# A change to a kernel

A Trainium2 kernel in raw Bass. Each change is traced through the code before it is run; then its result is given, and at the end why.

## The inputs

From the reference program:

~~~python
D_MODEL = 1024
BATCH = 1
SEQ = 256
DEPTH = 1
ATT_HEADS = 8
ATT_HEAD_DIM = 64
ATT_WIDTH = ATT_HEADS * ATT_HEAD_DIM
MOBA_BLOCK = 256
MOBA_TOPK = 3
MOBA_QBLOCK = 16
ROPE_THETA = 10000.0
HGRN_HEADS = 4
HGRN_KEY_DIM = 128
HGRN_VAL_DIM = 128
HGRN_FDIM = HGRN_HEADS * HGRN_KEY_DIM
HGRN_VDIM = HGRN_HEADS * HGRN_VAL_DIM
HGRN_CHUNK = 64
N_EXPERTS = 32
TOP_K = 4
D_EXPERT = 1024
SWIGLU_LIMIT = 7.0
SWIGLU_ALPHA = 1.702
MOE_BLOCK = 128
RMS_EPS = 1e-6
NEG = -1e30
IN_WIDTHS = [ATT_WIDTH, ATT_WIDTH, ATT_WIDTH,
             HGRN_FDIM, HGRN_FDIM, HGRN_VDIM, HGRN_VDIM,
             D_MODEL, D_MODEL]
D_IN = sum(IN_WIDTHS)
IN_SPLITS = list(np.cumsum(IN_WIDTHS)[:-1].tolist())
kernel_name = 'hybrid_moba_hgrn2_moe_block'
_drawn_inputs = setup_inputs
def setup_inputs(seed: int = 0) -> dict:
    key = jax.random.key(seed)
    ks = jax.random.split(key, 16)
    f32 = jnp.float32
    nrm = lambda k, shape, s: jax.random.normal(k, shape, f32) * s
    return {
        'x': jax.random.normal(ks[0], (BATCH, SEQ, D_MODEL), f32),
        'norm1_w': 1.0 + nrm(ks[1], (DEPTH, D_MODEL), 0.02),
        'w_in': nrm(ks[2], (DEPTH, D_MODEL, D_IN), D_MODEL ** -0.5),
        'moba_up': nrm(ks[3], (DEPTH, ATT_WIDTH, D_MODEL), ATT_WIDTH ** -0.5),
        'hgrn_lb_logits': nrm(ks[4], (DEPTH + 1, HGRN_FDIM), 0.1),
        'hgrn_norm_w': 1.0 + nrm(ks[5], (DEPTH, HGRN_VDIM), 0.02),
        'hgrn_up': nrm(ks[6], (DEPTH, HGRN_VDIM, D_MODEL), HGRN_VDIM ** -0.5),
        'w_out': nrm(ks[7], (DEPTH, D_MODEL, D_MODEL), D_MODEL ** -0.5),
        'norm2_w': 1.0 + nrm(ks[8], (DEPTH, D_MODEL), 0.02),
        'router_w': nrm(ks[9], (DEPTH, D_MODEL, N_EXPERTS), D_MODEL ** -0.5),
        'router_b': nrm(ks[10], (DEPTH, N_EXPERTS), 0.01),
        'w_gate_up': nrm(ks[11], (DEPTH, N_EXPERTS, D_MODEL, 2 * D_EXPERT), D_MODEL ** -0.5),
        'b_gate_up': nrm(ks[12], (DEPTH, N_EXPERTS, 2 * D_EXPERT), 0.01),
        'w_down': nrm(ks[13], (DEPTH, N_EXPERTS, D_EXPERT, D_MODEL), D_EXPERT ** -0.5),
        'b_down': nrm(ks[14], (DEPTH, N_EXPERTS, D_MODEL), 0.01),
        'final_norm_w': 1.0 + nrm(ks[15], (D_MODEL,), 0.02),
    }
def setup_inputs(seed=0):
    import zlib
    import numpy as np
    out = dict(_drawn_inputs(seed))
    spreads = {}
    factors = {'hgrn_lb_logits': 3.13,
     'hgrn_norm_w': 2.697,
     'b_gate_up': 8.0,
     'b_down': 8.0,
     'final_norm_w': 2.867}
    for name, (base, spread) in spreads.items():
        noise = np.random.default_rng([zlib.crc32(name.encode()), seed]).standard_normal(out[name].shape)
        drawn = base * np.exp(spread * noise) if base else spread * noise
        out[name] = __import__('jax').numpy.asarray(drawn.astype(out[name].dtype))
    for name, factor in factors.items():
        out[name] = (out[name] * factor).astype(out[name].dtype)
    return out
~~~

## The kernel

This version passes the check below. Parts that the changes do not touch are left out, as marked.

~~~python
import concourse.bass as bass
from concourse import mybir
from contextlib import ExitStack
F32 = mybir.dt.float32
F32R = mybir.dt.float32r
I32 = mybir.dt.int32
ALU = mybir.AluOpType
ACT = mybir.ActivationFunctionType
AX = mybir.AxisListType
P = 128
T = 256
TT = T // P
D = 1024
KD = D // P
HEADS, DH = 8, 64
GH, GK = 4, 128
CHUNK = 64
E = 32
# ... lines 19 to 26 left out
SLOTS = 11
PAIRS = E // 2
SCALE = DH ** -0.5
# ... lines 30 to 82 left out
class Steps:
    def __init__(self, eng, own):
        self.eng, self.own, self.count, self.last = eng, own, {}, None
    def did(self, ins, sem=None, by=1):
        sem = self.own if sem is None else sem
        key = sem.name
        self.count[key] = self.count.get(key, 0) + by
        ins.then_inc(sem, by)
        self.last = (sem, self.count[key])
    def settle(self):
        self.eng.wait_ge(*self.last)
def hybrid_block(nc, A, out):
    ctx = ExitStack()
    with ctx:
        def sb(name, shape, dt=F32):
            return ctx.enter_context(nc.sbuf_tensor(name, shape, dt))
        def sem(name):
            return ctx.enter_context(nc.semaphore(name))
# ... lines 101 to 128 left out
        XN = B[:, 0:TT * D].rearrange("p (t d) -> p t d", t=TT)
        M = sb("M", [P, 12 * 1024])
        S = sb("S", [P, 8, 4096])
        X = sb("X", [P, TT, D])
# ... lines 133 to 135 left out
        SMALL = sb("SMALL", [P, 672])
        ident, ucum = CST[:, 0:128], CST[:, 128:256]
        iota = CST[:, 256:256 + CAP]
        rowtab = CST[:, 320:320 + 2 * E].rearrange("p (g e) -> p g e", g=2)
# ... lines 140 to 143 left out
        SF = S[:].rearrange("p s n -> p (s n)")
        wr8 = [S[:, 8 - RING + s, :].rearrange("p (k n) -> p k n", k=KD) for s in range(RING)]
        wr4 = [S[:, 8 - RING + s, :].rearrange("p (k n) -> p k n", k=4) for s in range(RING)]
# ... lines 147 to 170 left out
        SELT = sb("SELT", [P, T])
        RW = SELT[:].rearrange("p (k e) -> p k e", k=KD)
        RB = SMALL[:, 640:640 + E]
        bias_raw = mpage(6)
        DN_B = mpage(6)[0:E, :]
        FW = mpage(6)
        squares_junk = mpage(7)[:, 512:1024]
        hTe = mpage(0).rearrange("p (k s) -> p k s", k=KD)
        Y = mpage(1)
        gate, up = mpage(2)[:, 0:512], mpage(2)[:, 512:1024]
        sg, act = mpage(3)[:, 0:512], mpage(3)[:, 512:1024]
        OUT = mpage(2, 2).rearrange("p (t d) -> p t d", t=TT)
        out_junk = mpage(4)[:, 0:512]
        actT = [mpage(4)[:, 512 * b:512 * b + 512].rearrange("p (c s) -> p c s", c=4) for b in range(2)]
        selT = SELT[:]
        sel = mpage(7)[:, 0:256].rearrange("p (t s) -> p t s", t=TT)
        selw = mpage(7)[:, 256:512].rearrange("p (t s) -> p t s", t=TT)
        wT = mpage(7)[0:E, 512:768]
        EXTRA = sb("EXTRA", [P, 4096])
        slots = [S[:, s, :] for s in range(8)] + [mpage(8, 4), EXTRA[:], B[:]]
# ... lines 191 to 195 left out
        ss, rstd, eps = SMALL[:, 0:2], SMALL[:, 2:4], SMALL[:, 4:5]
# ... lines 197 to 204 left out
        ssp = SMALL[:, 111:115].rearrange("p (t n) -> p t n", t=TT)
        ssb = SMALL[:, 115:117]
# ... lines 207 to 223 left out
        PS = [ctx.enter_context(nc.psum_tensor(f"PS{b}", [P, 512], F32)) for b in range(BANKS)]
        acc = [[PS[2 * t + n] for n in range(2)] for t in range(TT)]
        gu = [PS[4], PS[5]]
        gath, multi = PS[6], PS[7]
# ... lines 228 to 233 left out
        moe_small_loaded, bias_loaded, fw_loaded = sem("moe_small_loaded"), sem("bias_loaded"), sem("fw_loaded")
# ... lines 235 to 237 left out
        act_step, dve_step, pool_step = sem("act_step"), sem("dve_step"), sem("pool_step")
# ... lines 239 to 246 left out
        dx_ready, dx_exp, mix_step = sem("dx_ready"), sem("dx_exp"), sem("mix_step")
        round_moved, fin_step = sem("round_moved"), sem("fin_step")
        smax_ready, exp_ready, prob_ready = sem("smax_ready"), sem("exp_ready"), sem("prob_ready")
        osq_ready, rms_ready, sig_ready, yb_ready, mix_ready = (
            sem(n) for n in ("osq_ready", "rms_ready", "sig_ready", "yb_ready", "mix_ready"))
        root2_ready, rstd2_ready, xn2_ready = sem("root2_ready"), sem("rstd2_ready"), sem("xn2_ready")
# ... lines 253 to 260 stand in the diff
        hT_hi_ready, hT_lo_ready = sem("hT_hi_ready"), sem("hT_lo_ready")
        mix_hi_ready, mix_lo_ready = sem("mix_hi_ready"), sem("mix_lo_ready")
# ... lines 263 to 269 stand in the diff
        gath_filled, hTe_ready = sem("gath_filled"), sem("hTe_ready")
        gu_filled, gu_drained = sem("gu_filled"), sem("gu_drained")
        gate_ready, sigm_ready, act_ready = sem("gate_ready"), sem("sigm_ready"), sem("act_ready")
        up_ready = sem("up_ready")
        actT_filled, actT_ready = sem("actT_filled"), sem("actT_ready")
        y_filled, y_ready, moe_done = sem("y_filled"), sem("y_ready"), sem("moe_done")
# ... lines 276 to 290 left out
        wdn = A["w_down"].rearrange("l e (h p c) n -> (l e) h p (c n)", p=P, c=4)
        gu_slot = [w.rearrange("p (k n) -> p k n", k=2) for w in slots]
        dn_slot = [w.rearrange("p (k n) -> p k n", k=4) for w in slots]
        def ring(j, m):
            return (12 * j + m) % SLOTS, (12 * j + m) // SLOTS
        PER_ROUND = [(6 * E - 1 - n) // SLOTS + 1 for n in range(SLOTS)]
        def slot_src(e, m):
            src = wgu[e + m // 4, m % 4] if m < 8 else wdn[e + (m - 8) // 2, m % 2]
# ... lines 299 to 306 left out
        def _(sp):
            for tt in range(TT):
                sp.dma_start(X[:, tt, :], A["x"][0, tt * P:(tt + 1) * P, :]).then_inc(x_loaded[tt], 16)
            sp.dma_start(CST[:, 0:128], A["cst"][:, 0:128]).then_inc(ident_loaded, 16)
            def load(e, j, m):
                slot = ring(j, m)[0]
                sp.dma_start(slots[slot], slot_src(e, m)).then_inc(slot_loaded[slot], 16)
            for n, what in enumerate(LOADS):
                if what == GB1:
                    load(0, 0, 9)
                if what == "mu":
                    filled(sp, "kT1")
                    load(0, 0, 0)
                if what == "wo0":
                    filled(sp, "ya1")
                    load(0, 0, 1)
                if what == "wo1":
                    load(0, 0, 10)
                    sp.wait_ge(yb_ready, 1)
                    load(0, 0, 3)
                if n >= RING:
                    filled(sp, last_unit[LOADS[n - RING]])
                s = n % RING
                dst = wr4[s] if what in ("mu", "hu") else wr8[s]
                if n == 0:
                    sp.dma_start(dst[:, :, 0:256], load_src[what][:, :, 0:256]).then_inc(first_loaded, 16)
                    sp.dma_start(dst[:, :, 256:512], load_src[what][:, :, 256:512]).then_inc(w_loaded[s], 16)
                else:
                    sp.dma_start(dst, load_src[what]).then_inc(w_loaded[s], 16)
                if n == 1:
                    sp.dma_start(CST[:, 128:512], A["cst"][:, 128:512]).then_inc(cst_loaded, 16)
                    sp.dma_start(FRONT, A["cst"][:, 512:]).then_inc(cst_loaded, 16)
                    sp.dma_start(MSK, A["lmask"].rearrange("p (m t) -> p m t", t=CHUNK)).then_inc(lmask_loaded, 16)
            filled(sp, "hu3")
            load(0, 0, 5)
            sp.wait_ge(mix_ready, 1)
            load(0, 0, 8)
            filled(sp, "wo10")
            for m in (2, 6):
                load(0, 0, m)
            filled(sp, "wo11")
            for m in (4, 7):
                load(0, 0, m)
            def used(p, m):
                if m >= 8 and m % 2:
                    sp.wait_ge(y_filled, p * 2 + (m - 8) // 2 + 1)
                elif m % 4 == 3:
                    sp.wait_ge(gu_filled, (p * 2 + m // 4) * 2 + 2)
                else:
                    sp.wait_ge(weights_used, p * 8 + (m - m // 4 if m < 8 else 6 + (m - 8) // 2) + 1)
            def load_pair(p, e, j, stop=12):
                for m in range(stop):
                    used(p + (m - SLOTS) // 12, (m - SLOTS) % 12)
                    load(e, j, m)
            used(0, 0)
            load(0, 0, 11)
# ... lines 363 to 374 stand in the diff
                with sp.Fori(1, ROUNDS) as r:
                    with sp.If(most > r * CAP):
                        for m in range(12):
                            if m < SLOTS:
                                n = PER_ROUND[m] * SLOTS - SLOTS + m
                                used(r * PAIRS + (n // 12 - PAIRS), n % 12)
                            else:
                                used(r * PAIRS, m - SLOTS)
# ... lines 383 to 389 stand in the diff
            sp.wait_ge(out_stored, 16 * 2 * TT)
        @block.gpsimd
        def _(pool):
            st = Steps(pool, pool_step)
            st.did(nc.gpsimd.memset(reset, 1.0))
            st.settle()
# ... lines 396 to 398 left out
            for raw, units, done in ((qraw, "qa", q_roped), (kraw, "ka", k_roped)):
                for tt in range(TT):
# ... lines 401 to 404 left out
                    cs = rcos[:, tt, :].unsqueeze(1).to_broadcast([P, HEADS, 32])
                    sn = rsin[:, tt, :].unsqueeze(1).to_broadcast([P, HEADS, 32])
                    st.settle()
                    for f in range(2):
                        nc.gpsimd.tensor_tensor(t1[:, :, f, :], r4[:, :, f, :], cs, ALU.mult)
# ... lines 410 to 413 left out
                    st.did(nc.gpsimd.tensor_tensor(r4[:, :, 1, :], t1[:, :, 1, :], t2[:, :, 1, :], ALU.add), done)
# ... lines 415 to 418 left out
        def _(se):
            st = Steps(se, act_step)
# ... lines 421 to 425 left out
            def root(dst, src, scale):
                return nc.scalar.activation(dst, src, ACT.Sqrt, bias=eps, scale=scale)
            se.wait_ge(eps_ready, 1)
            st.did(nc.scalar.activation(ssb[:, 0:1], eps, ACT.Sqrt))
            for tt in range(TT):
                se.wait_ge(x_loaded[tt], 16)
                st.did(nc.scalar.activation(XN[:, tt, :], X[:, tt, :], ACT.Square, accum_out=ss[:, tt:tt + 1]))
                st.settle()
                st.did(root(rroot[:, tt:tt + 1], ss[:, tt:tt + 1], 1.0 / D), root_ready)
# ... lines 435 to 447 left out
            for tt in range(TT):
                filled(se, f"xT{tt}1")
                for a in range(4):
                    ins = nc.scalar.activation(HT1[:, 4 + a, P * tt:P * tt + P], bank(f"xT{tt}1")[:, P * a:P * a + P],
                                               ACT.Copy, scale=n1w[:, 4 + a:5 + a])
# ... lines 453 to 471 left out
            def decays(n):
# ... lines 473 to 477 left out
                nc.scalar.activation(d4[:, :, 0, :], d4[:, :, 0, :], ACT.Exp, scale=-1.0)
# ... lines 479 to 517 left out
            def exps(h):
                se.wait_ge(smax_ready, h + 1)
                s = SM[:, h % 4, :]
                nc.scalar.activation(s[:, 0:128], s[:, 0:128], ACT.Exp, bias=nmx[:, 2 * h:2 * h + 1], scale=SCALE,
                                     accum_out=rsum[:, 2 * h:2 * h + 1])
                st.did(nc.scalar.activation(s[:, 128:384], s[:, 128:384], ACT.Exp, bias=nmx[:, 2 * h + 1:2 * h + 2],
                                            scale=SCALE, accum_out=rsum[:, 2 * h + 1:2 * h + 2]), exp_ready)
# ... lines 525 to 533 left out
            for j in range(2):
                filled(se, f"o{j}")
                nc.scalar.activation(sq[:, 512 * j:512 * j + 512], bank(f"o{j}")[:], ACT.Square).then_inc(osq_ready, 1)
# ... lines 537 to 556 left out
            for dst, src in ((RW, A["router_w"].rearrange("l (k p) e -> p (l k) e", p=P)),
                             (RB, A["router_b"].to_broadcast([P, E]))):
# ... lines 559 to 589 left out
            for x in range(4):
                se.dma_start(bias_raw[E * x:E * x + E, :], b_gu[x % 2]).then_inc(bias_loaded, 16)
            def squares(tt, n):
                c = slice(512 * n, 512 * n + 512)
                wait_drained(se, f"wo{tt}{n}")
                st.did(nc.scalar.activation(squares_junk, X[:, tt, c], ACT.Square, accum_out=ssp[:, tt, n:n + 1]))
                st.settle()
                if n == 0:
                    st.did(nc.scalar.activation(ssb[:, tt:tt + 1], ssp[:, tt, 0:1], ACT.Identity, bias=eps, scale=1.0 / D))
                else:
                    st.did(nc.scalar.activation(rroot[:, tt:tt + 1], ssp[:, tt, 1:2], ACT.Sqrt,
                                                bias=ssb[:, tt:tt + 1], scale=1.0 / D), root2_ready)
# ... lines 602 to 613 left out
            for tt in range(TT):
                st.did(nc.scalar.activation(cum[:, tt, :], lg[:, tt, :], ACT.Exp, bias=nm4[:, tt:tt + 1]), lgexp_ready)
            st.settle()
            nc.scalar.copy(nm4, nm4).then_inc(y_ready, 1)
            se.wait_ge(bias_ready, 1)
            se.dma_start(DN_B, A["b_down"][0]).then_inc(moe_small_loaded, 16)
            def expert(i, b):
                for half in range(2):
                    se.wait_ge(gate_ready, 2 * i + half + 1)
                    c = slice(256 * half, 256 * half + 256)
                    nc.scalar.activation(sg[:, c], gate[:, c], ACT.Sigmoid, scale=ALPHA).then_inc(sigm_ready, 1)
            def drain_y(i, b):
                se.wait_ge(y_filled, i + 1)
                rows = slice(64 * b, 64 * b + 64)
                nc.scalar.copy(Y[rows, 0:512], multi[0:64, :])
                nc.scalar.copy(Y[rows, 512:1024], multi[64:128, :]).then_inc(y_ready, 1)
            def pair(p, last=False):
                expert(p * 2, 0)
                se.wait_ge(selT_filled, p + 1)
                nc.scalar.copy(selT, gath[:, 0:T]).then_inc(selT_drained, 1)
# ... lines 634 to 640 stand in the diff
            se.wait_ge(rounds_ready, 1)
            most = se.value_load(CMI[0:1, 0:1], min_val=0, max_val=T)
            with se.Fori(0, E // 2 - 1) as p:
                pair(p)
            se.dma_start(FW, A["final_norm_w"].unsqueeze(0).to_broadcast([P, D])).then_inc(fw_loaded, 16)
            pair(E // 2 - 1, last=True)
            with se.If(most > CAP):
                with se.Fori(1, ROUNDS) as r:
                    with se.If(most > r * CAP):
                        with se.Fori(0, E // 2) as p:
                            pair(r * (E // 2) + p)
            nc.scalar.activation(ssb[:, 0:1], eps, ACT.Sqrt)
# ... lines 653 to 675 stand in the diff
            v = nc.vector
            def drain(name, ins):
                st.did(ins, drained_by["dve"])
            st.did(v.memset(eps, EPS), eps_ready)
            def unit_norm(tt):
                ve.wait_ge(root_ready, tt + 1)
                st.did(v.reciprocal(rstd[:, tt:tt + 1], rroot[:, tt:tt + 1]))
                st.settle()
                st.did(v.tensor_scalar(XN[:, tt, :], X[:, tt, :], rstd[:, tt:tt + 1], None, ALU.mult), xn_ready)
# ... lines 685 to 718 left out
            for h in range(GH):
                c = slice(T * h, T * h + T)
# ... lines 721 to 725 left out
            def silu(j):
                ve.wait_ge(sgq_ready, j + 1)
                c = slice(512 * j, 512 * j + 512)
# ... lines 729 to 788 left out
            st.did(v.tensor_scalar(SMALL[:, 608:609], eps, 1.0, None, ALU.mult), qk_ready)
# ... lines 790 to 797 left out
            take_level("D", DIAG)
# ... lines 799 to 885 left out
            st.did(v.tensor_scalar(SMALL[:, 609:610], eps, 1.0, None, ALU.mult), mix_ready)
            def residual(tt, n):
# ... lines 888 to 895 left out
            def chosen(tt):
                ve.wait_ge(root2_ready, tt + 1)
                st.did(v.reciprocal(rstd[:, tt:tt + 1], rroot[:, tt:tt + 1]), rstd2_ready)
# ... lines 899 to 901 left out
                drain(f"lg{tt}", v.scalar_tensor_tensor(out=lt, in0=bank(f"lg{tt}")[:, 0:E], scalar=rstd[:, tt:tt + 1], in1=RB,
# ... lines 903 to 906 left out
                v4 = top8[:, tt, TOPK - 1:TOPK].to_broadcast([P, E])
# ... lines 908 to 919 left out
            def first_places(tt):
                filled(ve, f"pos{tt}")
                st.settle()
                drain(f"pos{tt}", v.scalar_tensor_tensor(out=posm[:, tt, :], in0=bank(f"pos{tt}")[:, 0:E], scalar=1.0,
                                                         in1=mask[:, tt, :], op0=ALU.add, op1=ALU.mult))
                st.settle()
                for f in range(2):
                    ins = v.tensor_scalar(sel[:, tt, CAP * f:CAP * f + CAP], iota[:, 0:CAP], posm[:, tt, f:f + 1],
                                          rstd[:, tt:tt + 1], ALU.is_equal, ALU.mult)
# ... lines 929 to 934 left out
            st.did(v.tensor_tensor(RW, RW, n2c.unsqueeze(2).to_broadcast([P, KD, E]), ALU.mult), router_ready)
            residual(0, 0)
            residual(1, 0)
            residual(0, 1)
            turned_in(0)
            chosen(0)
            residual(1, 1)
# ... lines 942 to 946 left out
            def select(e):
                for tt in range(TT):
                    for f in range(2):
                        ins = v.tensor_scalar(sel[:, tt, CAP * f:CAP * f + CAP], iota[:, 0:CAP],
                                              posm[:, tt, bass.ds(e + f, 1)], rstd[:, tt:tt + 1],
# ... lines 952 to 963 left out
            def drain_gathered(p):
                for part, src in enumerate((gath, multi if isinstance(p, int) and p == 0 else gu[0])):
                    ve.wait_ge(gath_filled, p * 2 + part + 1)
                    v.tensor_tensor(hTe[:, 4 * part:4 * part + 4, :], src[:].rearrange("p (k s) -> p k s", k=4),
                                    n2w[:, 4 * part:4 * part + 4].unsqueeze(2).to_broadcast([P, 4, P]),
                                    ALU.mult).then_inc(hTe_ready, 1)
            def activate(i, half):
                c = slice(256 * half, 256 * half + 256)
                ve.wait_ge(gu_filled, i * 2 + half + 1)
                g2 = gu[half][:].rearrange("p (n f) -> p n f", f=2)
                v.tensor_scalar(gate[:, c], g2[:, :, 0], LIMIT, None, ALU.min).then_inc(gate_ready, 1)
                v.tensor_scalar(up[:, c], g2[:, :, 1], LIMIT, -LIMIT, ALU.min, ALU.max).then_inc(gu_drained, 1)
                ve.wait_ge(gu_drained, i * 2 + half + 3)
                v.scalar_tensor_tensor(out=up[:, c], in0=up[:, c], scalar=1.0, in1=gate[:, c],
                                       op0=ALU.add, op1=ALU.mult).then_inc(up_ready, 1)
                ve.wait_ge(up_ready, i * 2 + half + 1)
                ve.wait_ge(sigm_ready, i * 2 + half + 1)
                v.tensor_tensor(act.rearrange("p (c q) -> p q c", c=4)[:, 64 * half:64 * half + 64, :],
                                up[:, c].rearrange("p (q c) -> p q c", c=4), sg[:, c].rearrange("p (q c) -> p q c", c=4),
                                ALU.mult).then_inc(act_ready, 1)
            def drain_actT(i, b):
                ve.wait_ge(actT_filled, i + 1)
                v.tensor_copy(actT[b], (gu[1] if b else multi)[:].rearrange("p (c s) -> p c s", c=4)).then_inc(actT_ready, 1)
            def pair(p, e, last=False):
                activate(p * 2, 0)
                select_weighted(e)
                if not last:
                    select(e + 2)
                activate(p * 2, 1)
                drain_actT(p * 2, 0)
                activate(p * 2 + 1, 0)
                activate(p * 2 + 1, 1)
                drain_actT(p * 2 + 1, 1)
                if not last:
                    bias_selector(e + 2)
                    drain_gathered(p + 1)
            st.did(v.tensor_copy(SMALL[:, 611:612], eps), gu_drained)
            st.did(v.tensor_copy(SMALL[:, 612:613], eps), gu_drained)
# ... lines 1002 to 1004 left out
            st.did(v.tensor_tensor(bias_parts[2 * E:4 * E], bias_raw[2 * E:4 * E], bias_parts[2 * E:4 * E], ALU.subtract),
# ... lines 1006 to 1013 left out
            st.did(v.tensor_tensor(wts, cum, wrec.unsqueeze(2).to_broadcast([P, TT, E]), ALU.mult), wts_ready)
            filled(ve, "all")
            drain("all", v.reduce_max(CM, bank("all")[:, 0:E], AX.X))
            st.settle()
            st.did(v.tensor_copy(CMI[0:1, 0:1], CM[0:1, 0:1]), rounds_ready)
            filled(ve, "wT")
            drain("wT", v.tensor_copy(wT, bank("wT")[0:E, 0:T]))
            st.settle()
            most = ve.value_load(CMI[0:1, 0:1], min_val=0, max_val=T)
            with ve.Fori(0, E // 2 - 1) as p:
# ... lines 1024 to 1030 stand in the diff
                        v.tensor_scalar(posm, posm, -float(CAP), None, ALU.add).then_inc(round_moved, 1)
                        bias_selector(0)
                        ve.wait_ge(round_moved, r)
                        select(0)
                        drain_gathered(r * (E // 2))
                        with ve.Fori(0, E // 2 - 1) as p:
# ... lines 1037 to 1060 stand in the diff
            n_unit = [0]
            def claim(name):
                for user in BANK_USER[name]:
                    wait_drained(pe, user)
                return bank(name)
            def begin(name):
# ... lines 1067 to 1093 left out
            for tt in range(TT):
                for j in range(2):
                    wait_drained(pe, f"xT{tt}{j}")
                for a in range(2):
                    for k in range(KD):
                        ins = mm(ps[:, T * a + P * tt:T * a + P * tt + P], w[:, k, P * a:P * a + P],
# ... lines 1100 to 1104 left out
            def split_T(name, what, j, hi=hT_hi, lo=hT_lo, lo_there=(hT_lo_ready, 1), kn=KD):
# ... lines 1106 to 1109 left out
                for a in range(2):
                    for w, x in ((w_h, hi), (w_l, hi), (w_h, lo)):
# ... lines 1112 to 1115 left out
                        for k in range(kn):
                            ins = mm(ps[:, T * a:T * a + T], w[:, k, P * a:P * a + P], x[:, k, :],
                                     start=(k == 0 and w is w_h and x is hi), stop=(k == kn - 1 and x is lo))
                end(ins)
            def split(name, what, tt, hi=hT_hi, lo=hT_lo, lo_there=(hT_lo_ready, 1)):
# ... lines 1121 to 1124 left out
                rows = slice(P * tt, P * tt + P)
                pe.wait_ge(hi_ready, n + 1)
                for k in range(KD):
                    mm(ps[:].rearrange("p (j n) -> p j n", j=2), hi[:, k, rows], w_h[:, k], start=(k == 0), stop=False)
                wait_lo(what, 1)
                for k in range(KD):
                    mm(ps[:], hi[:, k, rows], w_l[:, k, :], start=False, stop=False)
                pe.wait_ge(*lo_there)
                for k in range(KD):
                    ins = mm(ps[:].rearrange("p (j n) -> p j n", j=2), lo[:, k, rows], w_h[:, k], start=False,
# ... lines 1135 to 1139 left out
            def level(name):
                if name == "D":
# ... lines 1142 to 1152 left out
                for h in range(GH):
                    if name == "X":
                        ins = mm(ps[:, P * h:P * h + P], lhs[:, h, 0:P], rhs[:, h, P:T], start=True, stop=True)
                    elif name == "L6":
                        for b in range(2):
                            c = C * (GH * b + h)
                            ins = mm(ps[0:C, c:c + C], lhs[:, h, P * b:P * b + C],
                                     rhs[:, h, P * b + C:P * b + P], start=True, stop=True)
                    else:
                        for b in range(2):
                            for o in (0, C):
                                c = slice(P * b + o, P * b + o + C)
                                ins = mm(ps[o:o + C, C * (GH * b + h):C * (GH * b + h) + C], lhs[:, h, c], rhs[:, h, c],
# ... lines 1166 to 1175 left out
            def scores(h):
                both = begin(f"sc{h}"), bank(f"sc{h + 1}")
                claim(f"sc{h + 1}")
                for c, q, k in ((0, 0, 0), (128, 1, 1), (256, 1, 0)):
                    for f, ps in enumerate(both):
                        r = slice(64 * f, 64 * f + 64)
                        ins = mm(ps[:, c:c + P], qT[r, h // 2, P * q:P * q + P], kT[r, h // 2, P * k:P * k + P],
# ... lines 1183 to 1193 left out
            def recurrent_out(j):
                ps = begin(f"o{j}")
                for a in range(2):
                    h, o = 2 * j + a, T * a
                    c = slice(P * h, P * h + P)
                    for b in range(2):
                        ins = mm(ps[:, o + P * b:o + P * b + P], ib[:, b, c],
                                 AT[:, GH * b + h].rearrange("p f t -> p (f t)"), start=True, stop=(b == 0))
                    ins = mm(ps[:, o + P:o + T], ib[:, 0, c], CT[:, h, :], start=False, stop=True)
                end(ins)
            split("qa0", QA, 0)
            level("D")
# ... lines 1206 to 1264 left out
            def mixed():
# ... lines 1266 to 1288 left out
                for tt in range(TT):
                    for k in range(KD):
                        ins = mm(ps[tt][:].rearrange("p (j n) -> p j n", j=2), mix_lo[:, k, P * tt:P * tt + P], w_h[:, k],
# ... lines 1292 to 1294 left out
            def keep_clock(n, free_bank):
                for _ in range(n):
                    mm(free_bank[:], ident, CST[:, 0:512], start=True, stop=True)
# ... lines 1298 to 1300 left out
            def high1(ps, tt):
                pe.wait_ge(hi_ready, n + 1)
                for k in range(KD):
                    mm(ps[:].rearrange("p (j n) -> p j n", j=2), mix_hi[:, k, P * tt:P * tt + P], w1_h[:, k],
                       start=(k == 0), stop=False)
            def rest1(ps, tt):
                wait_lo("wo1", 1)
                for k in range(KD):
                    mm(ps[:], mix_hi[:, k, P * tt:P * tt + P], w1_l[:, k, :], start=False, stop=False)
            def low1(ps, tt):
                for k in range(KD):
                    ins = mm(ps[:].rearrange("p (j n) -> p j n", j=2), mix_lo[:, k, P * tt:P * tt + P], w1_h[:, k],
                             start=False, stop=(k == KD - 1))
                end(ins, f"wo{tt}1")
            def turned_x1(tt, half):
                ps = claim(f"x1T{tt}{half}")
                wait_drained(pe, f"wo{tt}{half}")
                for a in range(4):
                    c = 512 * half + P * a
                    ins = tr(ps[:, P * a:P * a + P], X[:, tt, c:c + P], ident)
                end(ins, f"x1T{tt}{half}")
            def logits(tt, half):
                ps = claim(f"lg{tt}") if half == 0 else bank(f"lg{tt}")
                wait_drained(pe, f"x1T{tt}{half}")
                for k in range(4 * half, 4 * half + 4):
                    ins = mm(ps[:, 0:E], HT[:, k, P * tt:P * tt + P], RW[:, k, :], start=(k == 0), stop=(k == KD - 1))
                if half:
                    end(ins, f"lg{tt}")
            def places(tt):
                ps = claim(f"pos{tt}")
                if tt:
                    mm(ps[:, 0:E], ones, mask[:, 0, :], start=True, stop=False)
                pe.wait_ge(mask_ready, tt + 1)
                end(mm(ps[:, 0:E], ucum, mask[:, tt, :], start=(tt == 0), stop=True), f"pos{tt}")
            def hidden(tt, k):
                return X[:, tt, 256 * (k // 2) + k % 2:256 * (k // 2) + 256:2]
            def first_gather(tt, part):
                for a in range(4):
                    ins = mm((multi if part else gath)[:, P * a:P * a + P], hidden(tt, 4 * part + a), sel[:, tt, :],
                             start=(tt == 0 and a == 0), stop=(tt == 1), skip_group_check=True)
# ... lines 1341 to 1367 left out
            for part in range(2):
                first_gather(1, part).then_inc(gath_filled, 1)
            def gather(p):
                pe.wait_ge(sel_ready, p + 1)
                for part, dst in enumerate((gath, gu[0])):
                    for a in range(4):
                        for tt in range(TT):
                            ins = mm(dst[:, P * a:P * a + P], hidden(tt, 4 * part + a), sel[:, tt, :],
                                     start=(tt == 0), stop=(tt == TT - 1))
                    ins.then_inc(gath_filled, 1)
            def totals():
                ps = bank("all")
                for tt in range(TT):
                    ins = mm(ps[:, 0:E], ones, mask[:, tt, :], start=(tt == 0), stop=(tt == TT - 1))
# ... lines 1382 to 1384 left out
                for tt in range(TT):
                    ins = tr(ps[0:E, P * tt:P * tt + P], wts[:, tt, 0:E], ident)
                end(ins, "wT")
            def combine():
                for tt in range(TT):
                    for n in range(2):
                        mm(acc[tt][n][:], selT[:, P * tt:P * tt + P], Y[:, 512 * n:512 * n + 512],
                           start=False, stop=True, skip_group_check=True)
            def arrived(at, m):
                r, j = at
                slot, before = ring(j, m)
                pe.wait_ge(slot_loaded[slot], r * (16 * PER_ROUND[slot]) + (before * 16 + 16))
                return slot
            def gate_up(at, i, m, b, opening):
                tok = slice(CAP * b, CAP * b + CAP)
                def one(half, k, slot, kk):
                    for g in range(2):
                        c = 1024 * g + 512 * half
                        ins = mm(gu[half][64 * g:64 * g + 64, :], hTe[:, k, tok], gu_slot[slot][:, kk, c:c + 512],
                                 start=(k == 0), stop=(k == KD - 1))
                    return ins
                for s in range(4):
                    if opening and m == 0 and s == 2:
                        pe.wait_ge(hTe_ready, 2)
                    slot = arrived(at, m + s)
                    if s < 3:
                        for kk in range(2):
                            for half in range(2):
                                if s == 0 and kk == 0:
                                    pe.wait_ge(gu_drained, i * 2 + half + 1)
                                ins = one(half, 2 * s + kk, slot, kk)
                        ins.then_inc(weights_used, 1)
                        if s == 2:
                            if opening:
                                pe.wait_ge(bias_ready, 1)
                            for half in range(2):
                                mm(gu[half][:], pick[:, b].rearrange("p g s -> p (g s)"),
                                   bias_parts[:, 512 * half:512 * half + 512], start=False, stop=False,
                                   skip_group_check=True)
                            if opening and m == 0:
                                totals()
                    else:
                        for half in range(2):
                            for kk in range(2):
                                ins = one(half, 6 + kk, slot, kk)
                            ins.then_inc(gu_filled, 1)
            def act_T(i, b):
                pe.wait_ge(act_ready, i * 2 + 2)
                if b:
                    pe.wait_ge(gu_drained, i * 2 + 4)
                else:
                    pe.wait_ge(y_ready, i + 1)
# ... lines 1437 to 1456 stand in the diff
                for tt in range(TT):
                    for n in range(2):
                        mm(acc[tt][n][:], wT[:, P * tt:P * tt + P], DN_B[:, 512 * n:512 * n + 512],
                           start=True, stop=True, skip_group_check=True)
            def add_residual():
                for tt in range(TT):
# ... lines 1463 to 1469 stand in the diff
                pe.wait_ge(hTe_ready, 1 if opening else p * 2 + 2)
                gate_up(at, i, 0, 0, opening)
                if not opening:
                    pe.wait_ge(y_ready, i + 1)
                    combine()
                else:
                    start_acc()
                pe.wait_ge(selw_ready, p + 1)
                for tt in range(TT):
                    ins = tr(gath[:, P * tt:P * tt + P], selw[:, tt, :], ident)
                ins.then_inc(selT_filled, 1)
                act_T(i, 0)
# ... lines 1482 to 1505 stand in the diff
                        gather(r * PAIRS)
# ... lines 1507 to 1519 stand in the diff
    import numpy as np
    c = np.zeros((P, 1024), np.float32)
    r = np.arange(P)
    c[:, 0:128] = np.eye(P)
    c[:, 128:256] = r[:, None] < r[None, :]
    c[:, 256:256 + CAP] = 1 + np.arange(CAP)[None, :]
    for x in range(4):
        c[E * x:E * x + E, 320 + E * (x % 2):320 + E * (x % 2) + E] = np.eye(E)
# ... lines 1528 to 1542 left out
def kernel(**inputs):
# ... lines 1544 to 1553 left out
    out = nc.dram_tensor("out_0_dram", (1, T, D), F32, kind="ExternalOutput").ap()
# ... lines 1555 to 1557 left out
~~~

## The check

Each version is built for the chip and then run in the instruction-level simulator with its race detector on. The run must end, and the outputs must be finite and agree with the reference within bounds. A version can fail by a data race, a semaphore race, a deadlock, NaN or inf, wrong values, a read of memory that it has not written, or a refusal by the build. The simulator fills memory that was never written with NaN and refuses most reads of bytes that still belong to an earlier tile.

## Change 1, to the kernel above

~~~diff
--- before.py
+++ after.py
@@ -253,8 +253,8 @@
         first_sel_ready = sem("first_sel_ready")
         lgmax_ready, lgexp_ready, mask_ready, wts_ready, rounds_ready = (
             sem(n) for n in ("lgmax_ready", "lgexp_ready", "mask_ready", "wts_ready", "rounds_ready"))
-        weighted, root3_ready, rstd_ready, out_ready, out_stored, last_y_ready = (
-            sem(n) for n in ("weighted", "root3_ready", "rstd_ready", "out_ready", "out_stored", "last_y_ready"))
+        root3_ready, rstd_ready, out_ready, out_stored, last_y_ready, left_y_filled = (
+            sem(n) for n in ("root3_ready", "rstd_ready", "out_ready", "out_stored", "last_y_ready", "left_y_filled"))
         squared = [sem(f"squared{n}") for n in range(2)]
         ident_loaded = sem("ident_loaded")
         hi_ready, lo_ready = sem("hi_ready"), {"dve": sem("lo_ready_dve"), "pool": sem("lo_ready_pool")}
@@ -263,7 +263,8 @@
         ya_lo_ready, o_ready, o_hi_ready = sem("ya_lo_ready"), sem("o_ready"), sem("o_hi_ready")
         first_loaded, cst_loaded, router_loaded = sem("first_loaded"), sem("cst_loaded"), sem("router_loaded")
         slot_loaded = [sem(f"slot_loaded{s}") for s in range(SLOTS)]
-        last_loaded = sem("last_loaded")
+        upper_loaded = sem("upper_loaded")
+        right_loaded = [sem(f"right_loaded{n}") for n in range(2)]
         weights_used = sem("weights_used")
         selw_ready = sem("selw_ready")
         sel_ready, selT_filled, selT_drained = sem("sel_ready"), sem("selT_filled"), sem("selT_drained")
@@ -363,12 +364,17 @@
             last = PAIRS - 1
             for j in range(1, last):
                 load_pair(j, 2 * j, j)
-            load_pair(last, E - 2, last, stop=11)
+            load_pair(last, E - 2, last, stop=10)
+            used(last + (10 - SLOTS) // 12, (10 - SLOTS) % 12)
+            first_slot, last_slot = ring(last, 10)[0], ring(last, 11)[0]
+            upper = wdn[E - 1, 0].rearrange("p (c n) -> p c n", c=4)
+            for cs, done in ((slice(0, 2), slot_loaded[first_slot]), (slice(2, 4), upper_loaded)):
+                sp.dma_start(dn_slot[first_slot][:, cs], upper[:, cs]).then_inc(done, 16)
             used(last, 11 - SLOTS)
-            last_slot = ring(last, 11)[0]
-            for part, done in ((0, slot_loaded[last_slot]), (1, last_loaded)):
-                sp.dma_start(S[:, last_slot, 2048 * part:2048 * part + 2048],
-                             wdn[E - 1, 1, :, 2048 * part:2048 * part + 2048]).then_inc(done, 16)
+            half = wdn[E - 1, 1].rearrange("p (c n) -> p c n", c=4)
+            for cs, left, done in ((slice(0, 4), 0, slot_loaded[last_slot]), (slice(0, 2), 512, right_loaded[0]),
+                                   (slice(2, 4), 512, right_loaded[1])):
+                sp.dma_start(dn_slot[last_slot][:, cs, left:left + 512], half[:, cs, left:left + 512]).then_inc(done, 16)
             sp.wait_ge(rounds_ready, 1)
             most = sp.value_load(CMI[0:1, 0:1], min_val=0, max_val=T)
             with sp.If(most > CAP):
@@ -383,7 +389,7 @@
                             load(0, 0, m)
                         for j in range(1, PAIRS):
                             load_pair(r * PAIRS + j, 2 * j, j)
-            for n, (tt, half) in enumerate(((0, 0), (0, 1), (1, 0))):
+            for n, (tt, half) in enumerate(((0, 1), (0, 0), (1, 1))):
                 c = slice(512 * half, 512 * half + 512)
                 sp.wait_ge(out_ready, n + 1)
                 sp.dma_start(out[0, tt * P:(tt + 1) * P, c], OUT[:, tt, c]).then_inc(out_stored, 16)
@@ -634,7 +640,7 @@
                 expert(p * 2 + 1, 1)
                 drain_y(p * 2, 0)
                 if last:
-                    se.wait_ge(y_filled, p * 2 + 2)
+                    se.wait_ge(left_y_filled, 1)
                     nc.scalar.copy(Y[64:128, 0:512], multi[0:64, :]).then_inc(y_ready, 1)
                 else:
                     drain_y(p * 2 + 1, 1)
@@ -653,23 +659,22 @@
             done = st.count[act_step.name]
             for tt in range(TT):
                 se.wait_ge(moe_done, tt + 1)
-                for n in range(2):
-                    if n == 1:
-                        se.wait_ge(weighted, tt + 1)
-                    nc.scalar.activation(out_junk, acc[tt][n][:], ACT.Square,
-                                         accum_out=ssp[:, tt, n:n + 1]).then_inc(squared[n], 1)
-                    se.wait_ge(squared[n], tt + 1)
-                    if n == 0:
-                        done += 1
-                        nc.scalar.activation(ssb[:, tt:tt + 1], ssp[:, tt, 0:1], ACT.Identity, bias=eps,
-                                             scale=1.0 / D).then_inc(act_step, 1)
-                se.wait_ge(act_step, done)
+                nc.scalar.activation(out_junk, acc[tt][0][:], ACT.Square, accum_out=ssp[:, tt, 0:1]).then_inc(squared[0], 1)
+                se.wait_ge(squared[0], tt + 1)
+                done += 1
+                nc.scalar.activation(ssb[:, tt:tt + 1], ssp[:, tt, 0:1], ACT.Identity, bias=eps,
+                                     scale=1.0 / D).then_inc(act_step, 1)
+            se.wait_ge(act_step, done)
+            for tt in range(TT):
+                se.wait_ge(moe_done, TT + tt + 1)
+                nc.scalar.activation(out_junk, acc[tt][1][:], ACT.Square, accum_out=ssp[:, tt, 1:2]).then_inc(squared[1], 1)
+                se.wait_ge(squared[1], tt + 1)
                 nc.scalar.activation(rroot[:, tt:tt + 1], ssp[:, tt, 1:2], ACT.Sqrt, bias=ssb[:, tt:tt + 1],
                                      scale=1.0 / D).then_inc(root3_ready, 1)
             se.wait_ge(rstd_ready, 2)
-            nc.scalar.activation(OUT[:, 1, 512:1024], OUT[:, 1, 512:1024], ACT.Copy, scale=rstd[:, 1:2]).then_inc(act_step, 1)
+            nc.scalar.activation(OUT[:, 1, 0:512], OUT[:, 1, 0:512], ACT.Copy, scale=rstd[:, 1:2]).then_inc(act_step, 1)
             se.wait_ge(act_step, done + 1)
-            se.dma_start(out[0, P:2 * P, 512:1024], OUT[:, 1, 512:1024]).then_inc(out_stored, 16)
+            se.dma_start(out[0, P:2 * P, 0:512], OUT[:, 1, 0:512]).then_inc(out_stored, 16)
         @block.vector
         def _(ve):
             st = Steps(ve, dve_step)
@@ -1024,7 +1029,7 @@
                 pair(p, p * 2)
             pair(E // 2 - 1, E - 2, last=True)
             ve.wait_ge(y_filled, E)
-            v.tensor_copy(Y[64:128, 512:1024], multi[64:128, :]).then_inc(last_y_ready, 1)
+            v.tensor_copy(Y[64:128, 512:1024], gath[64:128, :]).then_inc(last_y_ready, 1)
             with ve.If(most > CAP):
                 with ve.Fori(1, ROUNDS) as r:
                     with ve.If(most > r * CAP):
@@ -1037,24 +1042,18 @@
                             pair(r * (E // 2) + p, p * 2)
                         pair(r * (E // 2) + (E // 2 - 1), E - 2, last=True)
             f = Steps(ve, fin_step)
-            def weigh(tt, n):
-                ve.wait_ge(*((moe_done, tt + 1) if n else (squared[0], tt + 1)))
-                c = slice(512 * n, 512 * n + 512)
-                f.did(v.tensor_tensor(OUT[:, tt, c], acc[tt][n][:], FW[:, c], ALU.mult), weighted if n else None)
-            def scale(tt, halves):
+            ve.wait_ge(fw_loaded, 16)
+            for tt in range(TT):
+                ve.wait_ge(squared[0], tt + 1)
+                f.did(v.tensor_tensor(OUT[:, tt, 0:512], acc[tt][0][:], FW[:, 0:512], ALU.mult))
+            for tt in range(TT):
                 ve.wait_ge(root3_ready, tt + 1)
                 f.did(v.reciprocal(rstd[:, tt:tt + 1], rroot[:, tt:tt + 1]), rstd_ready)
                 f.settle()
-                for n in halves:
-                    c = slice(512 * n, 512 * n + 512)
-                    f.did(v.tensor_scalar(OUT[:, tt, c], OUT[:, tt, c], rstd[:, tt:tt + 1], None, ALU.mult), out_ready)
-            ve.wait_ge(fw_loaded, 16)
-            weigh(0, 1)
-            weigh(0, 0)
-            weigh(1, 1)
-            scale(0, (0, 1))
-            weigh(1, 0)
-            scale(1, (0,))
+                f.did(v.scalar_tensor_tensor(out=OUT[:, tt, 512:1024], in0=acc[tt][1][:], scalar=rstd[:, tt:tt + 1],
+                                             in1=FW[:, 512:1024], op0=ALU.mult, op1=ALU.mult), out_ready)
+                if tt == 0:
+                    f.did(v.tensor_scalar(OUT[:, 0, 0:512], OUT[:, 0, 0:512], rstd[:, 0:1], None, ALU.mult), out_ready)
         @block.tensor
         def _(pe):
             mm, tr = nc.tensor.matmul, nc.tensor.transpose
@@ -1437,20 +1436,50 @@
                 for c in range(4):
                     ins = tr((gu[1] if b else multi)[:, P * c:P * c + P], act[:, P * c:P * c + P], ident)
                 ins.then_inc(actT_filled, 1)
-            def down(at, i, m, b, final=False):
+            def down(at, i, m, b, between=False):
                 pe.wait_ge(actT_ready, i + 1)
                 if b:
                     pe.wait_ge(y_ready, i + 1)
                 for kh in range(2):
                     slot = arrived(at, m + kh)
                     for k in range(4):
-                        if final and kh == 1 and k == 2:
-                            pe.wait_ge(last_loaded, 16)
                         for n in range(2):
                             ins = mm(multi[64 * n:64 * n + 64, :], actT[b][:, k, 64 * kh:64 * kh + 64],
                                      dn_slot[slot][:, k, 512 * n:512 * n + 512],
                                      start=(kh == 0 and k == 0), stop=(kh == 1 and k == 3))
                     ins.then_inc(y_filled if kh else weights_used, 1)
+                    if between and kh == 0:
+                        act_T(i + 1, 1)
+            def combined(tt, n):
+                mm(acc[tt][n][:], selT[:, P * tt:P * tt + P], Y[:, 512 * n:512 * n + 512],
+                   start=False, stop=True, skip_group_check=True).then_inc(moe_done, 1)
+            def last_down(at, i, finish):
+                pe.wait_ge(actT_ready, i + 1)
+                pe.wait_ge(y_ready, i + 1)
+                def one(slot, kh, k, n):
+                    return mm((gath if n else multi)[64 * n:64 * n + 64, :], actT[1][:, k, 64 * kh:64 * kh + 64],
+                              dn_slot[slot][:, k, 512 * n:512 * n + 512], start=(kh == 0 and k == 0), stop=(kh == 1 and k == 3))
+                slot = arrived(at, 10)
+                for k in range(4):
+                    if k == 2:
+                        pe.wait_ge(upper_loaded, 16)
+                    for n in range(2):
+                        ins = one(slot, 0, k, n)
+                ins.then_inc(weights_used, 1)
+                slot = arrived(at, 11)
+                for k in range(4):
+                    ins = one(slot, 1, k, 0)
+                ins.then_inc(left_y_filled, 1)
+                pe.wait_ge(right_loaded[0], 16)
+                for k in range(2):
+                    one(slot, 1, k, 1)
+                if finish:
+                    pe.wait_ge(y_ready, E + 1)
+                    combined(0, 0)
+                pe.wait_ge(right_loaded[1], 16)
+                for k in range(2, 4):
+                    ins = one(slot, 1, k, 1)
+                ins.then_inc(y_filled, 1)
             def start_acc():
                 wait_drained(pe, "wT")
                 pe.wait_ge(moe_small_loaded, 16)
@@ -1463,7 +1492,7 @@
                     for n in range(2):
                         mm(acc[tt][n][:], ident, X[:, tt, 512 * n:512 * n + 512], start=False, stop=True,
                            skip_group_check=True)
-            def pair(r, j, last=False, residual=False, final=False):
+            def pair(r, j, last=False, residual=False, final=False, finish=False):
                 at, p, first = (r, j), r * PAIRS + j, j == 0
                 i = p * 2
                 opening = first and isinstance(r, int)
@@ -1482,24 +1511,29 @@
                 if residual:
                     add_residual()
                 gate_up(at, i + 1, 4, 1, False)
-                down(at, i, 8, 0)
-                act_T(i + 1, 1)
+                down(at, i, 8, 0, between=final)
+                if not final:
+                    act_T(i + 1, 1)
                 pe.wait_ge(selT_drained, p + 1)
                 if not last:
                     gather(p + 1)
-                down(at, i + 1, 10, 1, final=final)
-            def last_pairs():
+                if final:
+                    last_down(at, i + 1, finish)
+                else:
+                    down(at, i + 1, 10, 1)
+            def last_pairs(finish):
                 for j in range(PAIRS - 3, PAIRS - 1):
                     pair(0, j)
-                pair(0, PAIRS - 1, last=True, final=True)
-                pe.wait_ge(y_ready, E + 1)
-                pe.wait_ge(last_y_ready, 1)
+                pair(0, PAIRS - 1, last=True, final=True, finish=finish)
+                if not finish:
+                    pe.wait_ge(y_ready, E + 1)
+                    pe.wait_ge(last_y_ready, 1)
             for j in range(PAIRS - 3):
                 pair(0, j, residual=(j == PAIRS - 4))
             pe.wait_ge(rounds_ready, 1)
             most = pe.value_load(CMI[0:1, 0:1], min_val=0, max_val=T)
             with pe.If(most > CAP):
-                last_pairs()
+                last_pairs(False)
                 with pe.Fori(1, ROUNDS) as r:
                     with pe.If(most > r * CAP):
                         pe.wait_ge(gu_drained, r * (2 * E) + 2)
@@ -1507,13 +1541,15 @@
                         for j in range(PAIRS):
                             pair(r, j, last=(j == PAIRS - 1))
                         pe.wait_ge(y_ready, (r + 1) * E + 1)
+                for n in range(2):
+                    for tt in range(TT):
+                        combined(tt, n)
             with pe.Else():
-                last_pairs()
-            for tt in range(TT):
-                for n in range(2):
-                    ins = mm(acc[tt][n][:], selT[:, P * tt:P * tt + P], Y[:, 512 * n:512 * n + 512],
-                             start=False, stop=True, skip_group_check=True)
-                ins.then_inc(moe_done, 1)
+                last_pairs(True)
+                combined(1, 0)
+                pe.wait_ge(last_y_ready, 1)
+                for tt in range(TT):
+                    combined(tt, 1)
 _INS = ['x', 'norm1_w', 'w_in', 'moba_up', 'hgrn_lb_logits', 'hgrn_norm_w', 'hgrn_up', 'w_out', 'norm2_w', 'router_w',
         'router_b', 'w_gate_up', 'b_gate_up', 'w_down', 'b_down', 'final_norm_w']
 def shape_constants():
~~~

### Trace

1. The diff in order.
 - Semaphores: `weighted` and `last_loaded` go; `left_y_filled`, `upper_loaded` and two `right_loaded` come, a net gain of two.
 - Sync queue: the last pair's units 10 and 11 are split into two and three DMAs. The output stores change order.
 - Scalar: the last `Y` copy waits `left_y_filled`. The tail squares both left halves, then both right halves. It scales and stores `OUT[:, 1, 0:512]`.
 - Vector: the last `Y` quarter comes from `gath[64:128]` instead of `multi[64:128]`. The tail is rewritten around `scalar_tensor_tensor`.
 - Tensor: `down` gains `between`; `combined` and `last_down` are new; `last_pairs` gains `finish`, and the final combines move into the If and Else branches.

2. Are the split loads put in the right slots, after the right waits? Unit 10 of pair 15 is 12*15+10=190, and 190%11=3. Unit 11 is 191, slot 4. The wait for unit 10 is `used(15 - 1, 11)`, so `y_filled` >= 30. The previous tenant of slot 3 is load 179, which is pair 14 unit 11, and its last reader increments `y_filled` to 30. For unit 11, `used(15, 0)` waits `weights_used` >= 121. Load 180 is pair 15 unit 0, and 15 pairs at 8 increments plus one give 121. Both agree.

3. Does each matmul wait for the bytes it reads? In slot 3, `cs` 0:2 raises `slot_loaded[3]` and 2:4 raises `upper_loaded`; `last_down` waits `arrived(at, 10)` first and `upper_loaded` at k=2. In slot 4, columns 0:512 of all four k raise `slot_loaded[4]`, and the n=0 loop reads only those. The right columns of k 0,1 follow `right_loaded[0]`, and those of k 2,3 follow `right_loaded[1]`. Each in-flight piece has its own semaphore and every wait is for the full 16, which is what the Trainium skill's DMA page asks for. `slot_loaded` still gains 16 per unit, so `PER_ROUND` counts stay true in later rounds.

4. Can `act_T(31, 1)` inside `down(30)` deadlock? It waits `act_ready` >= 64 and `gu_drained` >= 66. `gu_drained` begins at 2 and gains 64 over 32 experts, giving 66. Expert 31's `gu_filled` 64 comes from `gate_up(at, i + 1, ...)`, issued before `down`. Vector reaches `activate(31, ...)` after `drain_actT(30, 0)`, which needs only the earlier `act_T(i, 0)`. Scalar's `expert(p * 2 + 1, 1)` precedes `drain_y(p * 2, 0)`. No cycle appears. The transposes go to `gu[1]`, while the open group is in `multi`, another bank.
 `actT[1]` is refilled while `down(30)` reads `actT[0]`; these are separate halves of page 4.

5. Is `gath` free when `last_down` opens a group there? Its prior contents are the selT transposes, read by `nc.scalar.copy(selT, gath[:, 0:T]).then_inc(selT_drained, 1)`. `pe.wait_ge(selT_drained, p + 1)` stands before `last_down`, and `last=True` skips the gather. `multi` is freed by `y_ready` >= 32: one initial increment plus experts 0 to 30 make 32, the last being `drain_y(30)`. The starts at k=0 go to `multi[0:64]` and `gath[64:128]`, each alone in its bank, so neither clears the other's bits.

6. Could Scalar read `multi[0:64]` while Tensor still writes that bank? `left_y_filled` sits on the n=0, kh=1, k=3 matmul. Matmuls complete in program order per the Trainium skill's TensorE page, so the whole left group is done. Later matmuls write `gath` and PS0, never `multi`. The remaining quarter is read by Vector from `gath[64:128]` after `y_filled` >= 32, which the k=3 right matmul raises. No collision remains there.

7. Is `Y` complete for `combined`? `combined(0, 0)` follows `y_ready` >= 33: 32 plus the last copy. It reads `Y[:, 0:512]`, whose rows 0:64 came from `drain_y(30)` and rows 64:128 from that copy. No wait cycle: the copy needs only `left_y_filled`, already issued. `combined(tt, 1)` follows `last_y_ready`. With rounds, `if not finish` waits both before any further gather into `gath`; later rounds use ordinary `down` into `multi`, and Scalar's round loop calls `pair` without `last`, so it drains with `drain_y`. Consistent.

8. Do the `moe_done` numbers name the right banks? Else order is (0,0), (1,0), (0,1), (1,1); the If branch loops n outside tt, the same order. Scalar waits 1, 2 for `acc[0][0]`, `acc[1][0]`, then 3, 4 for `acc[0][1]`, `acc[1][1]`. All match.

9. Does the earlier start of the tail overwrite something still in use? Once `moe_done` is 1, Scalar writes `out_junk`, page 4 columns 0:512, which is `actT[0]`. Its last reader is `down(30)`, earlier on Tensor; `last_down` still reads only `actT[1]`. Vector writes `OUT` over gate, up, sg and act; `act` was last read by `act_T(31, 1)`, before `combined(0, 0)`, and Vector has itself passed `y_filled` 32. `Y` and `selT` are not touched.

10. PSUM collisions between Scalar and Vector: Vector reads PS0 after `squared[0]` 1 and PS2 after 2, when Scalar moves on to PS2, PS1 and PS3. Vector reads PS1 after `root3_ready` 1, while Scalar may read PS3, and PS3 after `root3_ready` 2. Tensor's late writes to PS1 and PS3 come before `moe_done` 3 and 4. No bank is shared at any moment.

11. Scalar counts: two Identity instructions take `done` to base+2, waited before the roots read `ssb`; the final scale makes `done + 1`. Each `out_junk` write is followed by its `squared` wait. `ssp` is read after that wait.

12. Is `OUT[:, 1, 0:512]` complete when Scalar scales it? Vector writes it with `fin_step`, yet Scalar waits only `rstd_ready` 2. Between stand the reciprocal for tt=0, its settle, two more instructions, and the reciprocal for tt=1 on the same engine. The Trainium skill's PSUM page calls the VectorE queue strict FIFO, and its VectorE page says the next op does not start until the pipe empties; the write precedes a settled instruction. The same ordering covers the tensor_scalar on `OUT[:, 0, 0:512]`. This is the thinnest ordering, but a completed later Vector instruction stands behind it.

13. Operands: `scalar_tensor_tensor` has one PSUM tensor, `acc[tt][1]`; `FW` and `rstd` are in SBUF, and `f.settle()` covers `rstd`. The result is (acc*rstd)*FW, the right product.
 `out_ready` 1, 2, 3 name (0,1), (0,0), (1,1), the Sync store order; Scalar stores (1,0). `out_stored` reaches 64, the final wait.

14. Semaphore totals and the builder's bookkeeping are partly in left-out lines; a growth of two is small. The forecast is a pass. The riskiest new access is Vector's read of `gath[64:128, :]` beside Tensor's combines, closed by `ve.wait_ge(y_filled, E)` and, for reuse, `pe.wait_ge(last_y_ready, 1)`. Should it fail, a race on `OUT[:, 1, 0:512]` (step 12) would be the likeliest cause.

Verdict before the run: it passes the check (chance of passing: 88 in 100).

### Result

The version passed the check.

## Why change 1 passed

A near version failed with a data race:

~~~text
RaceCondition: Single-core race (core 0)
WRITE(S) without proper synchronization with prior op READ(S) which is PE instruction #3384, but this WRITE is only synchronized with PE instructions through #3381. The current op is SDMA packets on HWDGE queue of SP (qSPDynamicHW) engines 0,1,2,3,4,5,6,7,8,9,10,11,12,13,14,15 (#212 on engine 0).
Prior Instruction I-10384 :  PE Matmult out=[dt.float32@PS7_set:[[512, 64], [1, 512]]] in=[dt.float32@S_set+13312:[[32768, 128], [1, 512]], dt.float32@M_set+4800:[[12288, 128], [1, 64]]] start_tensor_calc=False stop_tensor_calc=False tile_size=(128, 64) tile_position=(0, 0) 
[cut]
~~~

From that version to this one:

~~~diff
--- before.py
+++ after.py
@@ -366,5 +366,5 @@
                 load_pair(j, 2 * j, j)
             load_pair(last, E - 2, last, stop=10)
-            used(last, 10 - SLOTS)
+            used(last + (10 - SLOTS) // 12, (10 - SLOTS) % 12)
             first_slot, last_slot = ring(last, 10)[0], ring(last, 11)[0]
             upper = wdn[E - 1, 0].rearrange("p (c n) -> p c n", c=4)
~~~

The place closest to breaking is the first DMA of unit 10 in the last pair. Units 10 and 11 are numbers 190 and 191, so they take slots 3 and 4. Slot 3 last held unit 179, pair 14's unit 11, read by expert 29's final `down` matmuls.

`used(last + (10 - SLOTS) // 12, (10 - SLOTS) % 12)` becomes `used(14, 11)`, a wait for `y_filled` >= 30, which those matmuls raise. In the previous kernel, `load_pair(..., stop=11)` formed the same pair of arguments.

The near version's `used(last, 10 - SLOTS)` is `used(15, -1)`. Since -1 % 4 is 3, it waits `gu_filled` >= (30 - 1) * 2 + 2 = 60, raised by `gate_up` of expert 29, before its `down`.

The message's operands fit: `S_set+13312` is slot 3 (12288) plus 1024, so k=1; `M_set+4800` is `actT[1]` (4608) plus 192, so k=1 and kh=1; PS7 is `multi`. The SP-queue write is likely the load into slot 3, ordered only through an earlier matmul.

The rule, that a refill must be ordered after its last reader, here by that reader's increment, comes from the code and the message.

The trace in hindsight. Step 2 decided it: 190 % 11 = 3, unit 179, `y_filled` 30.

Step 6, "never `multi`": if `most > CAP`, later rounds' `act_T` and `down` write `multi` again, after `pe.wait_ge(y_ready, E + 1)`; the combines also write PS1, PS2 and PS3. The conclusion stands.

Step 12, "the next op does not start until the pipe empties": the VectorE page also says this is not a data-visibility fence and that an unheld op starts earlier. What stands there is a later reciprocal's `rstd_ready` on the same FIFO queue. The run settles this for the checker; on a chip it is not run.

Step 14 noted that semaphore totals lie partly in left-out lines; the build's acceptance settles that.

To carry over. When a ring load is taken out of its helper to be split, evaluate the slot-free wait with real numbers, negative indices included, and check that the semaphore value it names shows the slot's last reader complete.
